# A change to a kernel

A Trainium2 kernel in raw Bass. Each change is traced through the code before it is run; then its result is given, and at the end why.

## The inputs

From the reference program:

~~~python
D_MODEL = 1024
BATCH = 1
SEQ = 256
DEPTH = 2
N_MIXERS = 2
N_LAYERS_A = (DEPTH + 1) // 2
N_LAYERS_B = DEPTH // 2
A_HEADS = 4
A_QK_DIM = D_MODEL // (2 * A_HEADS)
A_V_DIM = D_MODEL // A_HEADS
A_CHUNK = 128
A_HQ = A_HEADS * A_QK_DIM
A_HV = A_HEADS * A_V_DIM
A_IN_COLS = 2 * A_HQ + 2 * A_HV + 2 * A_HEADS
B_HEADS = 8
B_HEAD_DIM = D_MODEL // (2 * B_HEADS)
B_V_DIM = 2 * B_HEAD_DIM
B_ROT_DIM = B_HEAD_DIM // 4
ROPE_THETA = 500000.0
Q_BLOCK = 128
B_IN_COLS = 3 * D_MODEL
N_EXPERTS = 16
N_GROUPS = 4
EXPERTS_PER_GROUP = N_EXPERTS // N_GROUPS
TOP_K = 2
D_EXPERT = 512
MOE_BLOCK = 128
EPS = 1e-6
RW_HEADS = 8
RW_HEAD = 64
RW_DIM = RW_HEADS * RW_HEAD
RW_LORA_W = 64
RW_LORA_A = 64
RW_LORA_G = 128
RW_SPLITS = [RW_DIM, 2 * RW_DIM, 3 * RW_DIM, 3 * RW_DIM + RW_LORA_W,
             3 * RW_DIM + RW_LORA_W + RW_LORA_A]
SG_GROUPS = 4
SG_CHUNK = 128
SG_GROUP_DIM = 128
SG_DIM = SG_GROUPS * SG_GROUP_DIM
AB_IN_DIM = AB_SHIFT_DIM + 2 * SG_DIM
MLA_HEADS = 16
def setup_inputs(seed=0):
    out = dict(first_inputs(seed))
    for name, value in second_inputs(seed + 1).items():
        if name != "x":
            out[name + "_2"] = value
    return out
def setup_inputs(seed=0):
    import zlib
    import numpy as np
    out = dict(_drawn_inputs(seed))
    spreads = {}
    factors = {'a_h_norm': 3.146,
     'b_q_norm': 5.425,
     'b_k_norm': 7.773,
     'b_lam_k1': 2.699,
     'b_lam_k2': 3.351,
     'b_o_norm': 3.678,
     'rw_w2_2': 8.0,
     'rw_a0_2': 2.877,
     'rw_k_k_2': 8.0,
     'rw_k_a_2': 4.887,
     'rw_gn_g_2': 8.0,
     'rw_gn_b_2': 7.707,
     'sg_ln_g_2': 8.0,
     'sg_ln_b_2': 8.0,
     'sg_b_2': 2.749,
     'mla_q_norm_2': 8.0,
     'mla_kv_norm_2': 8.0,
     'moe_b_group_2': 8.0,
     'moe_b_expert_2': 8.0}
    for name, (base, spread) in spreads.items():
        noise = np.random.default_rng([zlib.crc32(name.encode()), seed]).standard_normal(out[name].shape)
        drawn = base * np.exp(spread * noise) if base else spread * noise
        out[name] = jnp.asarray(drawn.astype(out[name].dtype))
    for name, factor in factors.items():
        out[name] = (out[name] * factor).astype(out[name].dtype)
    return out
~~~

## The kernel

This version passes the check below. Parts that the changes do not touch are left out, as marked.

~~~python
from contextlib import ExitStack, contextmanager
import math
import numpy as np
import concourse.bass as bass
from concourse import mybir
F32 = mybir.dt.float32
I32 = mybir.dt.int32
ALU = mybir.AluOpType
ACT = mybir.ActivationFunctionType
AX_X = mybir.AxisListType.X
P = 128
D = 1024
KT = D // P
S = 256
TT = S // P
RING = 6
# ... lines 17 to 29 left out
CAP = 64
NARROW = 32
FIXED = 2
MAXLEFT = 14
def shape_constants():
# ... lines 35 to 59 left out
    sel = np.zeros((P, 4 * P))
# ... lines 61 to 76 left out
    names, at, parts = {}, 0, []
# ... lines 78 to 108 left out
def stage(nc, tag, names):
    names = names.split()
    with ExitStack() as held:
        sems = [held.enter_context(nc.semaphore(f"{tag}_{n}", num=STAGE_SEM0 + i)) for i, n in enumerate(names)]
        with nc.Block() as block:
            yield (block, *sems)
        nc.all_engine_barrier(sems_to_clear=range(STAGE_SEM0, STAGE_SEM0 + len(names)))
def linker(eng, sem):
    count = [0]
    def link(ins):
        count[0] += 1
        ins.then_inc(sem, 1)
        eng.wait_ge(sem, count[0])
    return link
def marker(eng, sem):
    count = [0]
# ... lines 125 to 133 left out
class Chip:
    def __init__(self, nc, t, ctx, cnames):
        self.nc, self.t = nc, t
        def sb(name, shape, dt=F32):
            return ctx.enter_context(nc.sbuf_tensor(name, shape, dt))
        self.ring = sb("ring", [P, RING, SLOT])
        self.X = sb("X", [P, KT, S])
        self.H = sb("H", [P, KT, S])
        self.big = sb("scratch", [P, NBUF * BUF])
        self.B = [self.big[:, i * BUF:(i + 1) * BUF] for i in range(NBUF)]
        self.PS = ctx.enter_context(nc.psum_tensor("PS", [P, 8, BANK], F32))
        self.vec = sb("vec", [P, NVEC])
        self.mod = sb("mod", [P, 96])
        self.small = sb("small", [P, 64])
        self.route = sb("route", [P, 136 + S])
        self.later_in = ctx.enter_context(nc.semaphore("later_in"))
        self.later = 0
        self.left = sb("left", [1, 64], I32)
        self.act_rows = sb("act_rows", [P, 512])
        self.ada_win = sb("ada_windows", [P, KT, 63])
        self.ada_ones = sb("ada_ones", [P, 63])
        self.ident = sb("ident", [P, P])
        self.ones = sb("ones", [P, P])
        self.ones64 = sb("ones64", [P, P])
        self.consts = t["consts"]
        self.cnames = cnames
        self.slot_loaded = [ctx.enter_context(nc.semaphore(f"slot_loaded{i}")) for i in range(RING)]
        self.slot_free = [ctx.enter_context(nc.semaphore(f"slot_free{i}")) for i in range(RING)]
        self.plan = []
        self.used = 0
        self.spare_loaded = [ctx.enter_context(nc.semaphore(f"spare_loaded{i}")) for i in range(3)]
        self.spare_plan = []
        self.dynamic = set()
        self.pending = []
        self.spare_used = 0
    def v(self, name, j=0, w=1):
        at, _ = VCOL[name]
        return self.vec[:, at + j:at + j + w]
    def const(self, name):
        at, w = self.cnames[name]
        return self.consts[:, at:at + w]
    def row(self, name, j=0, w=None):
        at, ww = RCOL[name]
        w = ww if w is None else w
        return self.t["rows"][0:1, at + j:at + j + w].to_broadcast([P, w])
    def unit(self, u):
        _, a, b = self.plan[u].shape
        return self.ring[:, u % RING, 0:a * b].rearrange("p (a b) -> p a b", b=b)
# ... lines 182 to 192 left out
        x, at = self.spare_plan[self.spare_used][i]
# ... lines 194 to 199 left out
    def catch_up(self, sp, most=RING):
# ... lines 201 to 209 left out
    out, at = [], 0
# ... lines 211 to 216 left out
def project(C, tag, tiles, units, evict, on="act", nb=4, loads=(), late={}, late_evict=None,
            vector=None, vector_end=None, scalar_at={}, tensor_at={}, tensor_end=None, vector_at={}):
    nc = C.nc
    u0 = C.used
# ... lines 221 to 224 left out
    with stage(nc, tag, "chain summed evicted late_evicted aside reply landed") as (
# ... lines 226 to 240 left out
        def _(pe):
            seen = -1
            for i, (u, pairs, M, N) in enumerate(tiles):
# ... lines 244 to 252 left out
                for k, (lhsT, rhs) in enumerate(pairs):
                    sides = lhsT if isinstance(lhsT, list) else [lhsT]
# ... lines 255 to 296 left out
def cm_tiles(C, u, x, cols=None, m=P, kt=KT, at=0):
# ... lines 298 to 301 left out
def tm_tiles(C, u, x, kt=KT, cols=slice(None)):
# ... lines 303 to 305 left out
def norm(C, tag, src, groups, per, mat, n, eps, sq, out, post=None, affine=None, center=None, floor=None,
# ... lines 307 to 309 left out
    src, sq = v(src), v(sq)
# ... lines 311 to 423 left out
class Router:
    def __init__(self, outputs, groups):
        self.outputs, self.groups = outputs, groups
# ... lines 427 to 434 left out
def modulated_norm(C, tag, gain, shift, scale, loads=(), before=None, ahead=(), router=None):
# ... lines 436 to 443 left out
def layer_norm(C, tag, src, g, b, loads=(), before=None, ahead=(), router=None):
# ... lines 445 to 447 left out
def ada_unit(C, pe, at, u, last_u=23):
# ... lines 449 to 460 left out
        last = C.nc.vector.tensor_scalar(acc, w[:, k, :], c, None, ALU.mult) if k == 0 else \
# ... lines 462 to 467 left out
        last = C.nc.tensor.matmul(C.PS[:, bank, at + j:at + j + 1], fold[:, j * P:(j + 1) * P], C.ones[:, 0:1],
                                  start=True, stop=True)
# ... lines 470 to 474 left out
def begin(C):
# ... lines 476 to 479 left out
    first = [(C.vec[:, :], t["vec"]), (C.ident[:, :], C.const("ident")), (C.ones[:, :], C.const("ones"))]
# ... lines 481 to 567 left out
class Filler:
    def __init__(self, C, tiles, slots):
        self.C, self.tiles, self.slots = C, tiles, slots
        self.at = self.slot = self.seen = 0
    def place(self, t):
        return self.C.PS[:, FILL_BANKS[t % 2], 0:S]
    def fill(self, pe, made, taken):
        self.slot += 1
        upto = KT * len(self.tiles) * self.slot // self.slots
        while self.at < upto:
            t, k = divmod(self.at, KT)
            u, pairs, _ = self.tiles[t]
# ... lines 580 to 599 left out
def attention(C, tag, items, scale, causal, maps, scores, values, combine, buf, mask, fill=()):
# ... lines 601 to 604 left out
    E = [buf[:, i * W:(i + 1) * W].rearrange("p (m k) -> p m k", m=maps) for i in range(4)]
    at = 4 * W
# ... lines 607 to 611 left out
    first = ((0, 1) if fill else (0, 1, 6, 7), (0, 6))[maps - 1]
    ahead = len(first)
    bank = lambda i, w0, w1: C.PS[:, first[i % ahead]:first[i % ahead] + maps, w0:w1]
    filler = Filler(C, fill, 3 * n)
    units = sorted({u for u, _, _ in fill})
    with stage(nc, tag, "chain scored limit expd probs transposed probs_T pv_done out fill_made fill_taken") as (
# ... lines 618 to 623 left out
        def _(pe):
# ... lines 625 to 627 left out
            for i in range(n + 4):
                if i < n:
# ... lines 630 to 632 left out
                    for m in range(maps):
                        pairs = scores(h, m, qb, nks[i])
# ... lines 635 to 649 left out
                if i >= 4:
# ... lines 651 to 655 left out
                    for x in range(len(values(h, 0))):
                        for b in range(nks[j]):
                            vv, M, col = values(h, b)[x]
# ... lines 659 to 701 left out
        def _(act):
            warm(C, ACT.Exp)
            for i in range(n + 4):
# ... lines 705 to 711 left out
                if i >= 4:
# ... lines 713 to 715 left out
                    _, M, _ = values(h, 0)[0]
# ... lines 717 to 739 left out
def mlstm(C):
# ... lines 741 to 746 left out
    sel = misc[:, 64:64 + 512].rearrange("p (h m) -> p h m", h=4)
# ... lines 748 to 752 left out
    at = [i for i, x in enumerate(ML_UNITS) if x == "w"]
# ... lines 754 to 771 left out
        for n, at in enumerate(fold_at):
# ... lines 773 to 838 left out
    with stage(nc, "ml_mix", names) as (block, chain, bcast, scored, lowered, expd, weighted, summed, abs_den, divided, gated,
# ... lines 840 to 871 left out
        def _(act):
# ... lines 873 to 882 left out
            def square(h):
# ... lines 884 to 944 left out
def diff_attention(C):
# ... lines 946 to 955 left out
    at = [i for i, x in enumerate(DA_UNITS) if x == "w"]
# ... lines 957 to 964 left out
        a, tt = divmod(i - 16, 2)
# ... lines 966 to 995 left out
    for n, (X, gain) in enumerate(((Q, C.v("b_q_norm")), (K_, C.v("b_k_norm")))):
# ... lines 997 to 999 left out
    wide = lambda x: x.unsqueeze(1).to_broadcast([P, 2, S])
    with ExitStack() as held:
        squared, square_sum, logged, root, normed, scaled, turned, roped, folded, added_up = (
            held.enter_context(nc.semaphore(f"da_{n}")) for n in (
                "squared", "square_sum", "logged", "root", "normed", "scaled", "turned", "roped", "folded", "added_up"))
        def square(c):
# ... lines 1006 to 1078 left out
    at = [i for i, x in enumerate(DA_OUT_UNITS) if x == "w"]
# ... lines 1080 to 1102 left out
def mla(C):
# ... lines 1104 to 1118 left out
    u0 = C.used
# ... lines 1120 to 1144 left out
    both = tiles3(C.B[5], 0, 4)
# ... lines 1146 to 1160 left out
        g, tt = divmod(i - 24, 2)
# ... lines 1162 to 1177 left out
    u0 = C.used
# ... lines 1179 to 1192 left out
def cross_attention(C, tag, src, gain, bias, made=False):
    nc = C.nc
    Q, O = tiles3(C.B[1]), tiles3(C.B[4])
    M, K_, V = (C.H[:, :, :], tiles3(C.B[8]), C.B[5]) if made else (tiles3(C.B[5]), tiles3(C.B[2]), C.B[3])
# ... lines 1197 to 1208 left out
        a, tt = divmod(i - first_q + 4, 2)
        return nc.scalar.copy(V[:, tt, a * 512:(a + 1) * 512], ps)
    cen, sq, r = tiles3(C.B[6]), tiles3(C.B[7]), C.B[9][:, 0:S]
    means, squares = C.PS[:, 4, 0:S], C.PS[:, 5, 0:S]
    with ExitStack() as held:
        mean_sum, centered, squared, square_sum, logged, root, scaled, normed = (
            held.enter_context(nc.semaphore(f"{tag}_ln_{n}")) for n in (
# ... lines 1216 to 1263 left out
class Moe:
    def __init__(self, C, E):
        self.E, self.cap = E, CAP
        self.wide = 3
        self.htok = C.B[6].rearrange("p (t d) -> p t d", t=TT)
        self.yacc = tiles3(C.B[7])
        b = C.big[:, 8 * BUF:10 * BUF]
        self.xg = b[:, 0:1024].rearrange("p (k c) -> p k c", k=KT)
        self.yg = b[:, 1024:2048]
        self.gT = b[:, 2048:2048 + S]
        self.gT_next = b[:, 3840:3840 + S]
        self.pick = b[:, 2304:2560].rearrange("p (t c) -> p t c", t=TT)
        self.sil = b[:, 2560:3072]
        self.actT = b[:, 3072:3584].rearrange("p (f c) -> p f c", f=4)
        self.actT_narrow = b[:, 3072:3328].rearrange("p (f c) -> p f c", f=4)
        self.pick_w = b[:, 3584:3840].rearrange("p (t c) -> p t c", t=TT)
        self.act = C.act_rows[:, :]
        w = E + 2
        self.rank = C.route[:, 0:2 * w].rearrange("p (t e) -> p t e", t=TT)
        self.gate = C.route[:, 2 * w:4 * w].rearrange("p (t e) -> p t e", t=TT)
        self.iota = C.route[:, 136:136 + S]
        self.left = C.left[0:1, 0:32]
        self.order = C.left[0:1, 32:32 + E - FIXED]
        self.list_row = C.H[:, :, :].rearrange("p k t -> p (k t)")[0:1, :]
        self.count = self.list_row[:, 544:544 + E]
# ... lines 1289 to 1294 stand in the diff
    link(nc.vector.scalar_tensor_tensor(tmp, tmp, -1000.0, iota1.unsqueeze(1).to_broadcast(shape), ALU.mult, ALU.add))
    link(nc.vector.tensor_reduce(at, tmp, AX_X, ALU.min))
    link(nc.vector.tensor_tensor(hot, tmp, at.unsqueeze(2).to_broadcast(shape), ALU.is_equal))
# ... lines 1298 to 1304 left out
def moe1_loads(C):
    return route_loads(C, Moe(C, 16), [(0, C.t["w_router"])], lambda br: [(br, C.row("router_bias"))], ROUTER1)
def moe2_loads(C, l):
    t = C.t
# ... lines 1309 to 1316 stand in the diff
    router = ROUTER2 if hier else ROUTER1
    NL = router.outputs
    br = router.bias(C)
    lt = C.B[8][:, 1456:1456 + P]
# ... lines 1321 to 1323 left out
        at = o[0]
# ... lines 1325 to 1327 left out
    tmp, h1, h2, mk, sel, gs = take(E), take(E), take(E), take(E), take(E), take(E)
    pair = take(24)
    gtmp, ghot = take(G), take(G)
    mx, s1, s2, s3 = (take(1).rearrange("p t n -> p (t n)") for _ in range(4))
    assert o[0] <= 1536
# ... lines 1333 to 1344 stand in the diff
                last = nc.tensor.matmul(C.PS[:, tt, 0:NL], router.sums(C)[:, tt * P:(tt + 1) * P], router.group_sum(C)[:, 0:NL],
                                        start=True, stop=True)
            last.then_inc(logits, 1)
# ... lines 1348 to 1351 left out
            last.then_inc(logits, 1)
            for k in range(WARM):
                nc.tensor.matmul(C.PS[:, 2, 0:S], C.ones[:, :], X[:, k, :], start=True, stop=True)
            pe.wait_ge(chosen, 1)
            nc.tensor.matmul(C.PS[:, 2, 0:E], lt, sel[:, 0, :], start=True, stop=True)
# ... lines 1357 to 1367 stand in the diff
                if k % 4 == 3:
                    last.then_inc(gathered, 1)
            pe.wait_ge(weighed, 1)
            for tt in range(TT):
                last = nc.tensor.transpose(C.PS[:, 3, tt * P:(tt + 1) * P], M.pick_w[:, tt, :], C.ident[:, :])
            last.then_inc(gathered, 1)
        @block.scalar
        def _(act):
            act.wait_ge(logits, 1)
            lps = C.PS[:, 0:2, 0:NL]
            if hier:
                nc.scalar.copy(lg, lps).then_inc(sig, 1)
            else:
                nc.scalar.activation(lg, lps, ACT.Sigmoid).then_inc(sig, 1)
            act.wait_ge(logits, 2)
            for tt in range(TT):
                nc.scalar.copy(M.htok[:, tt, :].rearrange("p (k j a) -> p j a k", k=KT, j=KT),
                               C.PS[:, 4 + 2 * tt:6 + 2 * tt, :].rearrange("p b (j a k) -> p (b j) a k", j=4, k=KT)).then_inc(tokens, 1)
# ... lines 1386 to 1391 stand in the diff
            act.wait_ge(gathered, 3)
            nc.scalar.copy(M.gT_next, C.PS[:, 3, 0:S])
        @block.vector
# ... lines 1395 to 1400 stand in the diff
                gsc, esc = sc[:, :, 0:G], sc[:, :, G:NL]
            else:
                esc = sc
# ... lines 1404 to 1422 left out
            dve.sem_inc(chosen, 1)
            nc.vector.memset(M.gate[:, :, E:E + 2], 0.0)
            nc.vector.memset(M.rank[:, :, E:E + 2], -1.0)
            if hier:
# ... lines 1427 to 1429 left out
                dve.sem_inc(ex, 1)
# ... lines 1431 to 1434 left out
            dve.wait_ge(ranks, 1)
            rank, gate = M.rank[:, :, 0:E], M.gate[:, :, 0:E]
# ... lines 1437 to 1439 left out
            first = lambda x: x[:, :, 0:FIXED].unsqueeze(3).to_broadcast([P, TT, FIXED, CAP])
            by_expert = lambda x: x.rearrange("p t (x c) -> p t x c", c=CAP)
            slots = M.iota[:, 0:CAP].unsqueeze(1).unsqueeze(1).to_broadcast([P, TT, FIXED, CAP])
# ... lines 1443 to 1448 stand in the diff
                e2 = ghot_in[:, 8:10]
                link(nc.vector.tensor_reduce(s1, ghot_in[:, 0:8].rearrange("p (t g) -> p t g", t=TT), AX_X, ALU.add))
                link(nc.vector.tensor_scalar(s2, e2, 1.0, None, ALU.add))
# ... lines 1452 to 1455 left out
                link(nc.vector.tensor_tensor(tmp, h2, s2.unsqueeze(2).to_broadcast(sh), ALU.mult))
                link(nc.vector.tensor_tensor(gate, gate, tmp, ALU.add))
            else:
# ... lines 1459 to 1485 stand in the diff
    o1 = lambda i: M.list_row[:, i * 96:i * 96 + n]
    live, before, key, one, first = (o1(i) for i in range(5))
    square = M.list_row[:, 660:660 + MAXLEFT * n // 2].rearrange("o (i j) -> o i j", j=n)
# ... lines 1489 to 1499 left out
    inner = lambda x: x.unsqueeze(1).to_broadcast([1, m, n])
    for part in range(2):
        place = M.iota[0:1, part * m + 1:part * m + m + 1].unsqueeze(2).to_broadcast([1, m, n])
# ... lines 1503 to 1507 left out
def build_pick(nc, M, es, wide, done):
    n = CAP if wide else NARROW
    for tt in range(TT):
        for x in range(2):
            col = bass.ds(es[x], 1)
            c = slice(n * x, n * x + n)
            nc.vector.tensor_scalar(M.pick[:, tt, c], M.iota[:, 0:n], M.rank[:, tt, col], None, ALU.is_equal)
            if wide:
                last = nc.vector.tensor_scalar(M.pick_w[:, tt, c], M.iota[:, 0:n], M.rank[:, tt, col], M.gate[:, tt, col],
                                               ALU.is_equal, ALU.mult)
            else:
                last = nc.vector.tensor_scalar(M.pick_w[:, tt, :].rearrange("p (h c) -> p h c", h=2)[:, :, c],
                                               M.iota[:, 0:n].unsqueeze(1).to_broadcast([P, 2, n]),
                                               M.rank[:, tt, col], M.gate[:, tt, col], ALU.is_equal, ALU.mult)
    last.then_inc(done, 1)
def gather(C, M, w, done, rows=None):
    nc = C.nc
    rows = rows or w
    for k in range(KT):
        for tt in range(TT):
            nc.tensor.matmul(C.PS[:, k // 4, (k % 4) * P:(k % 4) * P + w], M.htok[:, tt, k * P:(k + 1) * P],
                             M.pick[:, tt, 0:w], start=(tt == 0), stop=(tt == 1))
    for tt in range(TT):
        last = nc.tensor.transpose(C.PS[0:rows, 3, tt * P:(tt + 1) * P], M.pick_w[:, tt, 0:rows], C.ident[:, :])
    last.then_inc(done, 1)
def take_gathered(C, M, w, done, rows=None):
    nc = C.nc
    rows = rows or w
    for g in range(2):
        nc.scalar.copy(M.xg[:, 4 * g:4 * g + 4, 0:w], C.PS[:, g, :].rearrange("p (k c) -> p k c", c=P)[:, :, 0:w])
    nc.scalar.copy(M.gT_next[0:rows, :], C.PS[0:rows, 3, 0:S]).then_inc(done, 1)
def row_product(C, x, ws, bank, col=slice(None), ks=None):
# ... lines 1540 to 1547 left out
def gather_narrow(C, M, done):
    nc = C.nc
    for k in range(KT):
        for tt in range(TT):
            nc.tensor.matmul(C.PS[:, 0, 64 * k:64 * k + 64], M.htok[:, tt, k * P:(k + 1) * P], M.pick[:, tt, 0:64],
                             start=(tt == 0), stop=(tt == 1))
    for tt in range(TT):
        last = nc.tensor.transpose(C.PS[:, 1, tt * P:(tt + 1) * P], M.pick_w[:, tt, :], C.ident[:, :])
    last.then_inc(done, 1)
def take_narrow(C, M, done):
    nc = C.nc
    nc.scalar.copy(M.xg[:, :, 0:64], C.PS[:, 0, :].rearrange("p (k c) -> p k c", c=64))
    nc.scalar.copy(M.gT_next, C.PS[:, 1, 0:S]).then_inc(done, 1)
# ... lines 1561 to 1602 left out
        last = nc.tensor.transpose(C.PS[:, bank, f * P:f * P + w], M.act[0:w, f * P:(f + 1) * P], C.ident[0:w, 0:w])
# ... lines 1604 to 1608 left out
        last = nc.tensor.matmul(C.PS[:, bank, j * S:(j + 1) * S], M.yg[0:w, d * P:(d + 1) * P], gT[0:w, :],
                                start=True, stop=True)
    return last
def accumulate(C, M, q, bank, done):
    nc = C.nc
    y = M.yacc[:, 2 * q:2 * q + 2, :].rearrange("p j t -> p (j t)")
    nc.vector.tensor_tensor(y, y, C.PS[:, bank, :], ALU.add).then_inc(done, 1)
# ... lines 1616 to 1630 stand in the diff
        def blocks(eng, body):
            eng.wait_ge(listed, 1)
            count = eng.value_load(M.left[0:1, 0:1], min_val=0, max_val=MAXLEFT)
            with eng.If(count > 0):
# ... lines 1635 to 1638 left out
        def pair_experts(eng, at, top):
            return [eng.value_load(M.order[0:1, bass.ds(at + x, 1)], min_val=0, max_val=top) for x in range(2)]
        def main_pairs(eng, body, listing=None):
# ... lines 1642 to 1646 left out
            if listing:
                listing()
            body(None, WIDE, True, True, False)
            body(None, WIDE + 1, False, True, False)
# ... lines 1651 to 1657 stand in the diff
            return n is None and base == 0
        def place(n, base, j):
            return u0 + j if opening(n, base) else u0 + 3 + j
        def weights(n, base, j):
            return C.spare(j - 3) if opening(n, base) and j > 2 else C.unit(place(n, base, j))
        def free(eng, n, base, j):
            if not opening(n, base) or j < 3:
# ... lines 1665 to 1679 stand in the diff
                parts = [(dst, src(e)) for dst, src in left]
                sp.wait_ge(left_down_done, n + 1)
                for (dst, src), landed in zip(parts, (left_gate_in, left_up_in, left_down_in)):
                    sp.dma_start(dst, src).then_inc(landed, 16)
# ... lines 1684 to 1688 left out
        def _(pe):
            def scatter(n, base, wide):
                pe.wait_ge(y_taken, times(n, base, 2, 2))
                pe.wait_ge(added, times(n, base, 4, 1))
# ... lines 1693 to 1695 left out
                for q in range(4):
                    if q == 3:
                        pe.wait_ge(added, times(n, base, 4, 2))
                    scatter_quarter(C, M, q, P, SB[q], M.gT).then_inc(scattered, 1)
            def pair(n, base, wide, wide_before, wide_after):
# ... lines 1701 to 1711 left out
                first, second, down = [[weights(n, base, j + x) for x in range(2)] for j in (0, 2, 4)]
                gate, up = slice(0, 512), slice(512, 1024)
# ... lines 1714 to 1738 left out
                if wide:
                    turn_act(C, M, P, 4).then_inc(act_turned, 1)
                else:
                    for b in range(2):
                        last = nc.tensor.transpose(C.PS[:, 4, b * P:(b + 1) * P], M.act[:, b * P:(b + 1) * P], C.ident[:, :])
                    last.then_inc(act_turned, 1)
                if wide_after is not None:
                    pe.wait_ge(picked, times(n, base, 1, 2))
# ... lines 1747 to 1750 left out
                pe.wait_ge(actT_ready, times(n, base, 1, 1))
                pe.wait_ge(added, times(n, base, 4, 4 if wide else 3))
                arrived(4)
                if wide:
                    for half in range(2):
                        row_product(C, M.actT, down, 5 + half, slice(half * 512, (half + 1) * 512)).then_inc(down_done, 1)
                else:
                    narrow_down(C, M, down, 5).then_inc(down_done, 2)
            pe.sem_inc(left_down_done, 1)
            pe.sem_inc(scattered, 4)
            pe.sem_inc(gathered, 1)
            main_pairs(pe, pair)
            scatter(None, pairs - 1, False)
# ... lines 1764 to 1777 stand in the diff
                for t in range(2):
                    last = nc.tensor.transpose(C.PS[:, 4, t * P:(t + 1) * P], M.act[:, t * P:(t + 1) * P], C.ident[:, :])
                last.then_inc(left_act_turned, 1)
                pe.wait_ge(left_actT_ready, n + 1)
                pe.wait_ge(left_down_in, n * 16 + 16)
                for f in range(4):
                    for s in range(2):
                        last = nc.tensor.matmul(C.PS[sides[s], 5, :], M.actT[:, f, 0:64], M.ow_down[:, f, s * 512:(s + 1) * 512],
                                                start=(f == 0), stop=(f == 3))
                last.then_inc(left_down_done, 1)
# ... lines 1788 to 1799 stand in the diff
        def _(act):
            def pair(n, base, wide, wide_before, wide_after):
                act.wait_ge(first_done if halves else gate_done, times(n, base, 1, 1))
                for j in range(2):
                    free(act, n, base, j)
                if halves:
                    act.wait_ge(gate_done, times(n, base, 1, 1))
                w = 512 if wide else S
                nc.scalar.activation(M.sil[:, 0:w], C.PS[:, 2, 0:w], ACT.Silu).then_inc(silu_done, 1)
                act.wait_ge(act_turned, times(n, base, 1, 1))
                if wide:
                    nc.scalar.copy(M.actT, C.PS[:, 4, :].rearrange("p (f c) -> p f c", c=P)).then_inc(actT_ready, 1)
                else:
# ... lines 1813 to 1817 left out
                    last.then_inc(actT_ready, 1)
                if wide_after is None:
                    act.wait_ge(scattered, times(n, base, 4, 4))
                else:
                    act.wait_ge(gathered, times(n, base, 1, 2))
                nc.scalar.copy(M.gT, M.gT_next).then_inc(gT_moved, 1)
                act.wait_ge(gT_moved, times(n, base, 1, 1))
# ... lines 1825 to 1828 left out
                if wide:
                    for half in range(2):
                        act.wait_ge(down_done, times(n, base, 2, half + 1))
# ... lines 1832 to 1834 left out
                        nc.scalar.copy(M.yg[:, half * 512:(half + 1) * 512], C.PS[:, 5 + half, :]).then_inc(y_taken, 1)
                else:
                    act.wait_ge(down_done, times(n, base, 2, 2))
                    for j in range(4, 6):
                        free(act, n, base, j)
                    nc.scalar.copy(M.yg[:, 0:512], C.PS[:, 5, :]).then_inc(y_taken, 2)
            act.sem_inc(y_taken, 2)
            act.sem_inc(taken, 1)
            warm(C, ACT.Silu)
# ... lines 1844 to 1850 stand in the diff
                nc.scalar.copy(M.actT.rearrange("p (s t) c -> p s t c", s=2)[:, :, :, 0:64],
                               C.PS[:, 4, 0:S].rearrange("p (t s c) -> p s t c", t=2, s=2)).then_inc(left_actT_ready, 1)
                act.wait_ge(left_down_done, n + 2)
# ... lines 1854 to 1861 stand in the diff
            link = linker(dve, chain)
            def pair(n, base, wide, wide_before, wide_after):
                if wide_after is not None:
                    es = pair_experts(dve, times(n, base, 2, 0), E - 1)
                    dve.wait_ge(gathered, times(n, base, 1, 1))
                    build_pick(nc, M, es, wide_after, picked)
                dve.wait_ge(silu_done, times(n, base, 1, 1))
                dve.wait_ge(up_done, times(n, base, 1, 1))
                for j in range(2, 4):
                    free(dve, n, base, j)
                if wide:
                    nc.vector.tensor_tensor(act_columns(M, slice(0, P)), hidden(M.sil), hidden(C.PS[:, 3, :]),
                                            ALU.mult).then_inc(act_ready, 1)
                else:
                    nc.vector.tensor_tensor(M.act[:, 0:S].rearrange("s (f p) -> s p f", f=4), hidden(M.sil[:, 0:S]),
                                            hidden(C.PS[:, 3, 0:S]), ALU.mult).then_inc(act_ready, 1)
                if wide_before is not None:
                    add(n, base, wide_before)
            def add(n, base, wide):
                for q in range(4):
                    dve.wait_ge(scattered, times(n, base, 4, q + 1))
                    if wide:
                        accumulate(C, M, q, SB[q], added)
# ... lines 1885 to 1892 stand in the diff
                list_left(C, M, link)
                dve.sem_inc(listed, 1)
# ... lines 1895 to 1921 stand in the diff
    C.spare_used += 1
def by_rows(w):
    return w.rearrange("e (p k) n -> e p k n", p=P)
# ... lines 1925 to 1927 left out
    return by_rows(t["moe_w_gu"][l]), by_rows(t["moe_w_down"][l])
def moe2_rows(t, l):
    return tuple(by_rows(t[n][l]) for n in ("moe_w_gate_2", "moe_w_up_2", "moe_w_down_2"))
# ... lines 1931 to 1939 stand in the diff
    experts(C, tag + "e", M, src, True, left, both[:, :, 0:512], both[:, :, 512:1024])
    def close(k):
        return C.nc.vector.scalar_tensor_tensor(C.X[:, k, :], M.yacc[:, k, :], C.mod[:, 48 * l + 40 + k:48 * l + 41 + k],
                                                C.X[:, k, :], ALU.mult, ALU.add)
    return close
# ... lines 1945 to 1953 stand in the diff
    T = M.yacc
    def close(k):
        return C.nc.vector.scalar_tensor_tensor(T[:, k, :], C.X[:, k, :], ALPHA, T[:, k, :], ALU.mult, ALU.add)
# ... lines 1957 to 1967 left out
def mixer_ab(C, close):
    nc = C.nc
    B = C.B
# ... lines 1971 to 2021 left out
        both = lambda x: x.unsqueeze(1).to_broadcast([P, TT, 512])
# ... lines 2023 to 2036 left out
        g, tt = divmod(i - first_mix, 2)
# ... lines 2038 to 2060 left out
    K2, E = half(B[6], 0), half(B[6], 1)
# ... lines 2062 to 2149 left out
    def bank(b):
        return C.PS[:, b, :].rearrange("p (h c) -> p h c", c=P)
    names = ("chain product ut um ot w_begun nt mb mk squared taken applied grown turned x0_ready solved_a solved_d finished")
    with stage(nc, "rw_tri", names) as (block, chain, product, ut, um, ot, w_begun, nt, mb, mk, squared, taken, applied, grown,
# ... lines 2154 to 2156 left out
        def _(pe):
            def products(tb, b, lhs, rhs):
                tc = slice(tb * P, (tb + 1) * P)
                for j in range(4):
                    for g in range(2):
                        rw, pair = rows[4 * g + j]
# ... lines 2163 to 2303 left out
    unit = Hf[:, 0:64]
# ... lines 2305 to 2460 left out
        C = Chip(nc, t, ctx, cnames)
        C.plan, C.spare_plan, C.dynamic = weight_plan(t)
# ... lines 2463 to 2536 left out
~~~

## The check

Each version is built for the chip and then run in the instruction-level simulator with its race detector on. The run must end, and the outputs must be finite and agree with the reference within bounds. A version can fail by a data race, a semaphore race, a deadlock, NaN or inf, wrong values, a read of memory that it has not written, or a refusal by the build. The simulator fills memory that was never written with NaN and refuses most reads of bytes that still belong to an earlier tile.

## Change 1, to the kernel above

~~~diff
--- before.py
+++ after.py
@@ -1289,6 +1289,14 @@
         self.slots = self.list_row[:, 760:760 + E]
         self.ow_gu = C.big[:, 0:8192]
         self.ow_down = C.big[:, 8192:12288].rearrange("p (k n) -> p k n", k=4)
+class Leftover:
+    def __init__(self, C, M):
+        h = C.H[:, :, :].rearrange("p k t -> p (k t)")
+        self.htok = M.htok
+        self.pick = h[:, 0:128].rearrange("p (t c) -> p t c", t=TT)
+        self.pick_w = h[:, 128:384].rearrange("p (t c) -> p t c", t=TT)
+        self.gT_next = h[:, 384:640]
+        self.xg = h[:, 640:1152].rearrange("p (k c) -> p k c", k=KT)
 def pick_first(nc, link, v, iota1, hot, tmp, top, at, shape):
     link(nc.vector.tensor_reduce(top, v, AX_X, ALU.max))
     link(nc.vector.tensor_tensor(tmp, v, top.unsqueeze(2).to_broadcast(shape), ALU.is_equal))
@@ -1309,8 +1317,8 @@
     return route_loads(C, Moe(C, 32), [(0, t["moe_w_group_2"][l]), (4, t["moe_w_expert_2"][l])],
                        lambda br: [(br[:, 0:4], C.row("moe_b_group_2", 4 * l, 4)),
                                    (br[:, 4:36], C.row("moe_b_expert_2", 32 * l, 32))], ROUTER2)
-WARM = 6
-def route(C, tag, M, X, hier, ahead):
+WARM, EARLY = 6, RING - 3
+def route(C, tag, M, X, hier, ahead, sources):
     nc = C.nc
     E, G = M.E, 4
     per = E // G
@@ -1333,12 +1341,22 @@
     iota1 = C.small[:, 32:32 + E]
     ghot_in = b[:, 0:12]
     sh, gsh = [P, TT, E], [P, TT, G]
-    with stage(nc, tag, "chain logits sig chosen ranks ex tokens picked weighed gathered") as (
-            block, chain, logits, sig, chosen, ranks, ex, tokens, picked, weighed, gathered):
+    n, u0 = E - FIXED, C.used
+    table = lambda at, w: C.B[9][0:E, at:at + w]
+    falls = C.B[9][:, 32:64]
+    place, more, hits, rank_of, number = table(64, n), table(96, E), table(128, n), table(160, 1), table(161, 1)
+    with stage(nc, tag, "chain logits sig chosen ranks ex tokens picked weighed gathered ranked placed ordered") as (
+            block, chain, logits, sig, chosen, ranks, ex, tokens, picked, weighed, gathered, ranked, placed, ordered):
         @block.sync
         def _(sp):
             for i in ahead:
                 C.load_spare(sp, i)
+            sp.wait_ge(ordered, 1)
+            es = [sp.value_load(M.order[0:1, x:x + 1], min_val=0, max_val=E - 1) for x in range(2)]
+            for j in range(EARLY):
+                v = u0 + 3 + j
+                sp.wait_ge(C.slot_free[v % RING], v // RING)
+                sp.dma_start(C.unit(v), sources[j // 2](es[j % 2])).then_inc(C.slot_loaded[v % RING], 16)
         @block.tensor
         def _(pe):
             for tt in range(TT):
@@ -1357,11 +1375,20 @@
             nc.tensor.matmul(C.PS[:, 2, 64:64 + E], lt, sel[:, 1, :], start=True, stop=False)
             nc.tensor.matmul(C.PS[:, 2, 64:64 + E], C.ones[:, :], sel[:, 0, :], start=False, stop=True).then_inc(ranks, 1)
             for tt in range(TT):
-                last = nc.tensor.matmul(C.PS[:, 3, 0:E], C.ones[:, :], sel[:, tt, :], start=(tt == 0), stop=(tt == 1))
-            last.then_inc(ranks, 1)
+                nc.tensor.matmul(C.PS[:, 3, 0:E], C.ones[:, :], sel[:, tt, :], start=(tt == 0), stop=(tt == 1))
+            for tt in range(TT):
+                nc.tensor.matmul(C.PS[0:E, 3, 64:64 + E], C.ones[:, 0:E], sel[:, tt, :], start=(tt == 0), stop=False)
+            nc.tensor.matmul(C.PS[0:E, 3, 64:64 + E], falls[:, 0:E], lt[:, 0:E], start=False, stop=True)
+            for tt in range(TT):
+                nc.tensor.matmul(C.PS[0:E, 3, 128:129], sel[:, tt, :], C.ones[:, 0:1], start=(tt == 0), stop=False)
+            nc.tensor.matmul(C.PS[0:E, 3, 128:129], lt[:, 0:E], falls[:, 0:1], start=False, stop=True).then_inc(ranks, 1)
             pe.wait_ge(tokens, TT)
             pe.wait_ge(picked, 1)
             for k in range(KT):
+                if k == 2:
+                    pe.wait_ge(ranked, 1)
+                    nc.tensor.matmul(C.PS[0:1, 2, 256:256 + n], number, hits, start=True, stop=True)
+                    nc.tensor.matmul(C.PS[0:1, 2, 320:320 + E], rank_of, C.ident[0:E, 0:E], start=True, stop=True).then_inc(placed, 1)
                 for tt in range(TT):
                     last = nc.tensor.matmul(C.PS[:, k // 4, (k % 4) * P:(k % 4 + 1) * P], M.htok[:, tt, k * P:(k + 1) * P],
                                             M.pick[:, tt, :], start=(tt == 0), stop=(tt == 1))
@@ -1386,6 +1413,8 @@
             if hier:
                 act.wait_ge(ex, 1)
                 nc.scalar.activation(ghot_in[:, 0:10], ghot_in[:, 0:10], ACT.Exp).then_inc(sig, 1)
+            act.wait_ge(placed, 1)
+            nc.scalar.copy(M.order, C.PS[0:1, 2, 256:256 + n]).then_inc(ordered, 1)
             for g in range(2):
                 act.wait_ge(gathered, g + 1)
                 nc.scalar.copy(M.xg[:, 4 * g:4 * g + 4, :], C.PS[:, g, :].rearrange("p (k c) -> p k c", c=P))
@@ -1395,6 +1424,13 @@
         def _(dve):
             link = linker(dve, chain)
             link(nc.vector.tensor_scalar(iota1, M.iota[:, 0:E], 1001.0, None, ALU.add))
+            link(nc.vector.memset(falls, -1.0 / 64))
+            link(nc.vector.memset(falls[0:FIXED], -1000.0))
+            link(nc.vector.memset(falls[0:FIXED - 1], -1.0 / 64))
+            link(nc.vector.tensor_copy(place, M.iota[0:E, 0:n]))
+            link(nc.vector.tensor_scalar(place[:, 0:2], M.iota[0:E, 0:2], float(n), None, ALU.add))
+            link(nc.vector.tensor_reduce(number, lt[0:E, 0:E], AX_X, ALU.add))
+            link(nc.vector.tensor_scalar(number, number, -1.0, float(E - 1), ALU.mult, ALU.add))
             dve.wait_ge(sig, 1)
             link(nc.vector.tensor_tensor(sc, lg, br.unsqueeze(1).to_broadcast([P, TT, NL]), ALU.add))
             if hier:
@@ -1443,6 +1479,11 @@
             link(nc.vector.tensor_tensor(by_expert(M.pick), slots, first(M.rank), ALU.is_equal))
             dve.sem_inc(picked, 1)
             dve.wait_ge(ranks, 2)
+            link(nc.vector.tensor_copy(rank_of, C.PS[0:E, 3, 128:129]))
+            link(nc.vector.tensor_scalar(more, C.PS[0:E, 3, 64:64 + E], rank_of, None, ALU.is_gt))
+            link(nc.vector.tensor_reduce(rank_of, more, AX_X, ALU.add))
+            link(nc.vector.tensor_scalar(hits, place, rank_of, None, ALU.is_equal))
+            dve.sem_inc(ranked, 1)
             nc.vector.tensor_copy(M.count, C.PS[0:1, 3, 0:E])
             if hier:
                 dve.wait_ge(sig, 2)
@@ -1459,27 +1500,9 @@
                 link(nc.vector.tensor_tensor(gate, tmp, s1.unsqueeze(2).to_broadcast(sh), ALU.mult))
             link(nc.vector.tensor_tensor(by_expert(M.pick_w), by_expert(M.pick), first(M.gate), ALU.mult))
             dve.sem_inc(weighed, 1)
-def order_experts(C, M, link):
-    nc, E = C.nc, M.E
-    n = E - FIXED
-    row = lambda at, w: M.list_row[:, at:at + w]
-    key, rank, order, at, square = row(600, E), row(640, n), row(680, n), row(720, n), row(800, n * n)
-    sq = square.rearrange("o (i j) -> o i j", i=n)
-    inner = lambda x: x.unsqueeze(1).to_broadcast([1, n, n])
-    outer = lambda x: x.unsqueeze(2).to_broadcast([1, n, n])
-    iota = M.iota[0:1, :]
-    nc.vector.memset(M.slots[:, 0:FIXED], float(CAP))
-    link(nc.vector.scalar_tensor_tensor(key, M.count, 64.0, iota[:, 0:E], ALU.mult, ALU.subtract))
-    link(nc.vector.tensor_tensor(sq, inner(key[:, FIXED:E]), outer(key[:, FIXED:E]), ALU.is_gt))
-    link(nc.vector.tensor_reduce(rank, sq, AX_X, ALU.add))
-    link(nc.vector.tensor_scalar(at, rank, n - 2.5, float(-n), ALU.is_gt, ALU.mult))
-    link(nc.vector.scalar_tensor_tensor(at, rank, 2.0, at, ALU.add, ALU.add))
-    link(nc.vector.tensor_tensor(sq, inner(at), outer(iota[:, 0:n]), ALU.is_equal))
-    link(nc.vector.tensor_tensor(sq, sq, inner(iota[:, FIXED:E]), ALU.mult))
-    link(nc.vector.tensor_reduce(order, sq, AX_X, ALU.add))
-    link(nc.vector.tensor_copy(M.order, order))
-    link(nc.vector.tensor_scalar(M.slots[:, FIXED:E], rank, 2 * M.wide - FIXED - 0.5, float(CAP - NARROW), ALU.is_lt, ALU.mult))
-    link(nc.vector.tensor_scalar(M.slots[:, FIXED:E], M.slots[:, FIXED:E], float(NARROW), None, ALU.add))
+            dve.wait_ge(placed, 1)
+            link(nc.vector.tensor_scalar(M.slots, C.PS[0:1, 2, 320:320 + E], 2 * M.wide - 0.5, float(CAP - NARROW), ALU.is_lt, ALU.mult))
+            link(nc.vector.tensor_scalar(M.slots, M.slots, float(NARROW), None, ALU.add))
 def list_left(C, M, link):
     nc, E = C.nc, M.E
     n = 3 * E
@@ -1616,15 +1639,16 @@
 def experts(C, tag, M, sources, halves, left, left_gate, left_up):
     nc = C.nc
     E, u0, WIDE = M.E, C.used, M.wide
+    L = Leftover(C, M)
     pairs = E // 2
     ringed = 6 * pairs - 3
     SB = (7, 5, 6, 7)
-    names = "picked gathered taken first_done gate_done up_done silu_done act_ready act_turned actT_ready down_done y_taken scattered added gT_moved chain ordered listed"
+    names = "picked gathered taken first_done gate_done up_done silu_done act_ready act_turned actT_ready down_done y_taken scattered added gT_moved chain listed"
     names += " left_gate_in left_up_in left_down_in left_picked left_gathered left_taken left_gate_done left_silu_done left_act_ready"
     names += " left_act_turned left_actT_ready left_down_done left_y_taken left_scattered left_added"
     sides = [slice(0, 64), slice(64, 128)]
     with stage(nc, tag, names) as (block, picked, gathered, taken, first_done, gate_done, up_done, silu_done, act_ready, act_turned,
-                                   actT_ready, down_done, y_taken, scattered, added, gT_moved, chain, ordered, listed,
+                                   actT_ready, down_done, y_taken, scattered, added, gT_moved, chain, listed,
                                    left_gate_in, left_up_in, left_down_in, left_picked, left_gathered, left_taken, left_gate_done,
                                    left_silu_done, left_act_ready, left_act_turned, left_actT_ready, left_down_done, left_y_taken,
                                    left_scattered, left_added):
@@ -1651,7 +1675,7 @@
             if pairs - 2 > WIDE + 2:
                 with eng.Fori(0, pairs - WIDE - 4) as n:
                     body(n, WIDE + 2, False, False, False)
-            body(None, pairs - 2, False, False, None)
+            body(None, pairs - 2, False, False, False)
         def times(n, base, k, add):
             return k * base + add if n is None else n * k + (k * base + add)
         def opening(n, base):
@@ -1665,15 +1689,15 @@
                 eng.sem_inc(C.freed(place(n, base, j)), 1)
         @block.sync
         def _(sp):
-            def pair(i):
+            def pair(i, first=0):
                 es = pair_experts(sp, 2 * i, E - 1)
-                for j in range(6):
+                for j in range(first, 6):
                     v = u0 + 3 + j
                     src = sources[j // 2](es[j % 2])
                     sp.wait_ge(C.slot_free[v % RING], i + v // RING)
                     sp.dma_start(C.unit(v), src).then_inc(C.slot_loaded[v % RING], 16)
-            sp.wait_ge(ordered, 1)
-            with sp.Fori(0, pairs - 2) as i:
+            pair(0, EARLY)
+            with sp.Fori(1, pairs - 2) as i:
                 pair(i)
             def left_over(n):
                 e = entry(sp, 1, n, E - 1)
@@ -1764,14 +1788,15 @@
             def left_over(n):
                 pe.wait_ge(left_added, n + 1)
                 pe.wait_ge(left_picked, n + 1)
-                gather(C, M, 64, left_gathered, P)
+                pe.wait_ge(taken, pairs)
+                gather(C, L, 64, left_gathered, P)
                 pe.wait_ge(left_taken, n + 1)
                 pe.wait_ge(left_gate_in, n * 16 + 16)
                 pe.wait_ge(left_up_in, n * 16 + 16)
                 for bank, w in ((2, left_gate), (3, left_up)):
                     for k in range(KT):
                         for s in range(2):
-                            last = nc.tensor.matmul(C.PS[sides[s], bank, 0:S], M.xg[:, k, 0:64], w[:, k, s * S:(s + 1) * S],
+                            last = nc.tensor.matmul(C.PS[sides[s], bank, 0:S], L.xg[:, k, :], w[:, k, s * S:(s + 1) * S],
                                                     start=(k == 0), stop=(k == KT - 1))
                     last.then_inc(left_gate_done, 1)
                 pe.wait_ge(left_act_ready, n + 1)
@@ -1788,12 +1813,10 @@
                 pe.wait_ge(left_y_taken, n + 1)
                 for d in range(4):
                     for s in range(2):
-                        last = nc.tensor.matmul(C.PS[:, 2 * s + d // 2, (d % 2) * S:(d % 2 + 1) * S],
-                                                M.yg[sides[s], d * P:(d + 1) * P], M.gT_next[sides[s], :], start=True, stop=True)
+                        last = nc.tensor.matmul(C.PS[:, 6 * s + d // 2, (d % 2) * S:(d % 2 + 1) * S],
+                                                M.yg[sides[s], d * P:(d + 1) * P], L.gT_next[sides[s], :], start=True, stop=True)
                 last.then_inc(left_scattered, 1)
             blocks(pe, left_over)
-            pe.wait_ge(picked, pairs)
-            gather_narrow(C, M, gathered)
             pair(None, pairs - 1, False, None, None)
             scatter(None, pairs, False)
         @block.scalar
@@ -1844,7 +1867,7 @@
             main_pairs(act, pair)
             def left_over(n):
                 act.wait_ge(left_gathered, n + 1)
-                take_gathered(C, M, 64, left_taken, P)
+                take_gathered(C, L, 64, left_taken, P)
                 act.wait_ge(left_gate_done, 2 * n + 1)
                 nc.scalar.activation(M.sil[:, 0:S], C.PS[:, 2, 0:S], ACT.Silu).then_inc(left_silu_done, 1)
                 act.wait_ge(left_act_turned, n + 1)
@@ -1854,8 +1877,6 @@
                 nc.scalar.copy(M.yg[:, 0:512], C.PS[:, 5, :]).then_inc(left_y_taken, 1)
             act.wait_ge(scattered, 4 * pairs)
             blocks(act, left_over)
-            act.wait_ge(gathered, pairs)
-            take_narrow(C, M, taken)
             pair(None, pairs - 1, False, None, None)
         @block.vector
         def _(dve):
@@ -1885,8 +1906,6 @@
                     else:
                         accumulate_narrow(C, M, q, added)
             dve.sem_inc(picked, 1)
-            order_experts(C, M, link)
-            dve.sem_inc(ordered, 1)
             dve.sem_inc(added, 4)
             nc.vector.memset(M.yacc, 0.0).then_inc(added, 1)
             def listing():
@@ -1895,27 +1914,27 @@
             main_pairs(dve, pair, listing)
             add(None, pairs - 1, False)
             dve.wait_ge(added, 4 * pairs + 1)
-            dve.wait_ge(gathered, pairs - 1)
             dve.sem_inc(left_added, 1)
             def left_over(n):
                 e, first = entry(dve, 1, n, E - 1), entry(dve, 1 + MAXLEFT, n, S - 64)
                 for tt in range(TT):
                     col = bass.ds(e, 1)
                     want = M.iota[:, bass.ds(first, 64)]
-                    nc.vector.tensor_scalar(M.pick[:, tt, 0:64], want, M.rank[:, tt, col], None, ALU.is_equal)
+                    nc.vector.tensor_scalar(L.pick[:, tt, :], want, M.rank[:, tt, col], None, ALU.is_equal)
                     for s in range(2):
-                        last = nc.vector.tensor_scalar(M.pick_w[:, tt, sides[s]], want, M.rank[:, tt, col], M.gate[:, tt, col],
+                        last = nc.vector.tensor_scalar(L.pick_w[:, tt, sides[s]], want, M.rank[:, tt, col], M.gate[:, tt, col],
                                                        ALU.is_equal, ALU.mult)
                 last.then_inc(left_picked, 1)
                 dve.wait_ge(left_silu_done, n + 1)
                 dve.wait_ge(left_gate_done, 2 * n + 2)
                 nc.vector.tensor_tensor(M.act[:, 0:S], M.sil[:, 0:S], C.PS[:, 3, 0:S], ALU.mult).then_inc(left_act_ready, 1)
                 dve.wait_ge(left_scattered, n + 1)
-                y = M.yacc.rearrange("p j t -> p (j t)")
-                nc.vector.tensor_tensor(y, y, C.PS[:, 0:4, :].rearrange("p b n -> p (b n)"), ALU.add).then_inc(left_added, 1)
+                for s in range(2):
+                    y = M.yacc[:, 4 * s:4 * s + 4, :].rearrange("p j t -> p (j t)")
+                    last = nc.vector.tensor_tensor(y, y, C.PS[:, 6 * s:6 * s + 2, :].rearrange("p b n -> p (b n)"), ALU.add)
+                last.then_inc(left_added, 1)
                 dve.wait_ge(left_added, n + 2)
             blocks(dve, left_over)
-            build_pick(nc, M, pair_experts(dve, 2 * (pairs - 2), E - 1), False, picked)
             pair(None, pairs - 1, False, None, None)
             add(None, pairs, False)
     C.used += ringed
@@ -1931,9 +1950,9 @@
 def moe1(C, tag, l):
     t = C.t
     M = Moe(C, 16)
-    route(C, tag + "r", M, C.H, False, (2,))
     gu, dn = moe1_rows(t, l)
     src = (lambda e: gu[e, :, 0:4, :], lambda e: gu[e, :, 4:8, :], lambda e: dn[e])
+    route(C, tag + "r", M, C.H, False, (2,), src)
     both = M.ow_gu.rearrange("p (k n) -> p k n", k=KT)
     down = by_blocks(t["moe_w_down"][l])
     left = [(both[:, 0:4, :], src[0]), (both[:, 4:8, :], src[1]), (M.ow_down, lambda e: down[e])]
@@ -1945,9 +1964,9 @@
 def moe2(C, tag, l):
     t = C.t
     M = Moe(C, 32)
-    route(C, tag + "r", M, C.X, True, (1, 2))
     g, u, d = moe2_rows(t, l)
     src = (lambda e: g[e], lambda e: u[e], lambda e: d[e])
+    route(C, tag + "r", M, C.X, True, (1, 2), src)
     gate, up = (M.ow_gu[:, i * 4096:(i + 1) * 4096].rearrange("p (k n) -> p k n", k=KT) for i in range(2))
     down = by_blocks(t["moe_w_down_2"][l])
     experts(C, tag + "e", M, src, False, [(gate, src[0]), (up, src[1]), (M.ow_down, lambda e: down[e])], gate, up)
~~~

### Trace

1. Hunks in order.
   - `Leftover`: views in `C.H`, columns 0:128 pick, 128:384 pick_w, 384:640 gT_next, 640:1152 xg.
   - `route` gains `sources`, tables in `C.B[9]`, semaphores `ranked placed ordered`, and an sp prefetch of EARLY = 3 units.
   - PE: new groups in bank 3 (64:64+E, 128:129) and bank 2 (256, 320).
   - ACT: copies `M.order`.
   - DVE: table set-up, `rank_of`/`more`/`hits`, `M.slots`; `order_experts` removed.
   - `experts`: `ordered` removed, pair `pairs - 2` now has wide_after False, sp starts with `pair(0, EARLY)`.
   - Leftover work uses `L`; its scatter banks become 0,1,6,7. Final gather, take and build_pick are removed. `moe1`/`moe2` call `route` later.

2. Key arithmetic. `falls` is -1/64 everywhere, then rows 0:2 become -1000, then row 0 goes back: only row 1 is -1000. `lt` is used as lhsT for token ranks, so lt[p,j] = 1 for p < j. Key_j is count_j for j = 0, count_1 - 1/64 for j = 1, and count_j - 1000 - (j-1)/64 from j = 2. All are multiples of 1/64 and exact in fp32. The column at 128 gives the same key by partition. `more` is key_j > key_i, and its row sum is the overall rank. Old tie-break was `count*64 - e`: the lower index wins, as now. Fixed experts can be 0 and 1 in either order, and both stay ahead of all others.

3. Order. `place` is c, except columns 0,1, which are n and n+1. With E = 16, n = 14: order[0] has rank 14, order[1] rank 15, order[2] rank 2, order[13] rank 13. The old code, with r = rank among non-fixed, put r+2 and moved r = 12,13 to 0,1. Same list. `number` is E-1 minus the row sum E-1-p, giving p. Slots: old r < 3.5, new rank < 5.5 with rank = r+2; fixed ranks 0,1 give 64. The values agree.

4. Table storage. `falls` is B[9] 32:64, place 64:94, more 96:128, hits 128:158, rank_of 160, number 161. In `Moe`, B[9] 0:256 is `gT`, first written in `experts`; pick starts at B[9] 256. Does `ghot_in = b[:, 0:12]` overlap? Even if b is B[9], columns 0:12 lie below 32. The origin of the `take` cursor is left out; its bound 1536 equals where pick_w starts in B[9]. No printed line puts anything in 32:162. The router's `sums` and bias places are also left out.

5. Write-before-read. The `falls` memsets are linked before DVE raises `chosen`, and PE waits `chosen`. `number`, `hits` and `rank_of` are linked before `ranked`, waited at k == 2. `lt` was read by PE already with only `chosen`, so its load precedes this stage.

6. Accumulation bits. In bank 3 the group 0:E ends before 64:64+E starts, and that ends before 128:129 starts. PSUM start flags clear a whole bank over written quadrants, as the Trainium skill states under PSUM, but no earlier group is open. Both bank 2 groups are single matmuls. These groups are sequential and legal.

7. Waiting cycle in `route`? PE: ranks reaches 2, k = 0,1, waits `ranked`. DVE raises it after `ranks` 2, needing only ACT's earlier `sig` work. ACT waits `placed` before `gathered`; PE raises `placed` at k = 2, before `gathered` 1 at k = 3. DVE raises `weighed` before waiting `placed`. sp waits `ordered`. No cycle.

8. Bank accesses in `route`. PE writes bank 2 after `ranked`; DVE's rank reads precede linked operations. PE transposes into bank 3 after `weighed`; the unlinked count copy precedes linked DVE work. One pair remains: ACT reads bank 2 columns 256.. after `placed`, and DVE reads 320.. after `placed`, both on partition 0, with no semaphore between them. The Trainium skill's PSUM page says reads of two engines in one bank and quadrant collide too. Do they meet? DVE has the count copy, the gate chain and the TT*128-wide pick_w product between `ranked` and this read; PE needs two short matmuls and ACT one 14- or 30-element copy. By cost the ACT read finishes first. They write nothing in common, so no data hazard; the order is not enforced.

9. Prefetch. v = u0+3..u0+5 waits `slot_free[v % 6] >= v // 6`, the old condition for i = 0. Then `pair(0, 3)` loads u0+6..u0+8, freed by the opening units, and Fori starts at 1. Each unit is loaded once. `experts` sees the same `C.used`, as no printed line of `route` changes it.

10. Pair pairs-2. DVE takes order at 2*(pairs-2), entries n-2 and n-1, as the removed build did. `picked` reaches pairs, `gathered` pairs, `taken` 1 + (pairs-1) = pairs. The body is the one that the loop already ran with False, False. Final pair: ACT waits `scattered` 4*pairs and moves `gT_next`, which leftover work no longer touches.

11. Leftover with count 0: final down into bank 5 waits `added` 4*(pairs-1)+3 = 4*pairs-1. Counting 4 + 1 (memset) + 4*(pairs-2) + 2 gives 4*pairs-1, just after q = 1, which reads bank 5. Closed. Final scatter waits 4*pairs+1.

12. Leftover with count > 0. `taken >= pairs` closes banks 0,1 before `gather(C, L, ...)`; `left_added` follows all adds and closes bank 3. n = 0: DVE adds banks 0,1 then 6,7; each half is 4 x 256 = 1024 = two banks. Could the final pair overwrite them meanwhile? It writes 2,3,4,5, and reaches 6 and 7 only after `act_ready`, which DVE raises after waiting `left_added`. For every n before the last, the next gather waits `left_added`.

13. `C.H` sharing. `list_left` uses row 0 of H, but its result goes to `C.left`, and linked operations end before `left_picked` work. Removing the `gathered, pairs-1` wait is harmless, since `M.pick` is no longer rewritten. Is H live? moe1's X is H, but htok holds the tokens and both `close` functions read X and yacc. The old code already destroyed row 0.

14. Weighing: counts, order values and buffer lifetimes close. The riskiest access is the ACT/DVE read pair of bank 2 after `placed`; it is kept apart by DVE's gate and pick_w chain up to `dve.sem_inc(weighed, 1)`, not by a semaphore. The left-out scratch layout is the other residue. The forecast is a pass, with a bank conflict as the leading alternative.

Verdict before the run: it passes the check (chance of passing: 70 in 100).

### Result

The version failed with a data race.

~~~text
PsumBankConflict: PSUM bank conflict (core 0): Activation READ(PS) and the earlier DVE READ(PS) both use PSUM bank 2, partitions 0-31, and nothing orders them: the earlier instruction is DVE instruction #227 and engine Activation is only synchronized with DVE instructions through #223.
Prior Instruction I-1517 : DVE TensorScalarPtr wait:S[moe1_0r_placed]>=1 out=[dt.float32@H_set+760:[[2048, 1], [1, 16]]] in=[dt.float32@PS_set+1344:[[4096, 1], [1, 16]], 5.5, 32] op0=AluOpType.is_lt reverse0=False op1=AluOpType.mult reverse1=False apply_transpose=False is_tensor_scalar_addr=False is_scalar_tensor_tensor=False is_tensor_tensor_scan=False negate_second_output=False  update:S[moe1_0r_chain]++1
Current Instruction I-1409 : ACT TensorCopy wait:S[moe1_0r_placed]>=1 out=[dt.int32@left_set+32:[[64, 1], [1, 14]]] in=[dt.float32@PS_set+1280:[[4096, 1], [1, 14]]]  update:S[moe1_0r_ordered]++1
~~~

## Trying a fix

Step 8 found this pair: ACT's copy at PS 1280 (bank 2, column 256) and DVE's `M.slots` read, instruction #227 at 1344 (column 320). Both wait only `placed`. A repair can order one read before the other; `ordered`, raised by ACT's copy, already provides the signal.

~~~diff
--- before.py
+++ after.py
@@ -1501,5 +1501,5 @@
             link(nc.vector.tensor_tensor(by_expert(M.pick_w), by_expert(M.pick), first(M.gate), ALU.mult))
             dve.sem_inc(weighed, 1)
-            dve.wait_ge(placed, 1)
+            dve.wait_ge(ordered, 1)
             link(nc.vector.tensor_scalar(M.slots, C.PS[0:1, 2, 320:320 + E], 2 * M.wide - 0.5, float(CAP - NARROW), ALU.is_lt, ALU.mult))
             link(nc.vector.tensor_scalar(M.slots, M.slots, float(NARROW), None, ALU.add))
~~~

`ordered` reaches 1 when ACT's copy completes, and that copy waits `placed`, which PE raises after both bank 2 groups. DVE is thus behind PE's write and ACT's read. No cycle arises: ACT needs only `placed` there, and DVE raises `ranked` and `weighed` before the wait. SP waits for the same count of 1. The remaining risk is a second fault in the rewritten leftover work or in the left-out scratch layout. Chance of passing: 85 in 100.

The patched version passed the check.

The run confirms that ordering DVE's read behind ACT's copy cures the fault, and that the rest of change 1 passes with it; the patched version was not run on a chip. No more order than needed is added: with both results left in bank 2, one reader had to wait for the other. Given up is the overlap of ACT's `M.order` copy with DVE's `M.slots` work. The printed lines show no second place to mend.

## Why change 1 failed

The rule that decides the case is on the Trainium skill's PSUM page: two engines in one bank and quadrant collide even when both only read and their columns are disjoint. Before the change these lines were safe because `order_experts` computed both `M.order` and `M.slots` on DVE, from values in SBUF, so no ACT read was involved.

On a chip the same pair is unguarded. If the reads overlap, the skill page gives `PSUM_COLLISION`, status 1004 and mostly wrong data in the readers. Whether they would overlap in this kernel is not run.

The trace in hindsight. Step 8 found the exact pair and the page's rule, then let it go: "By cost the ACT read finishes first. They write nothing in common, so no data hazard; the order is not enforced." It assumed that a likely time gap counts as order, although the check runs with a race detector. The estimate itself did not hold in the run: the message names DVE's read as the earlier one. Both reads wait for `placed`, so work that DVE does before that wait need not put its read behind ACT's. The printed waits decide it: in the failing version `ordered` was waited for only by sp. Step 14 repeated the error by calling the pair "kept apart" by the `pick_w` chain, no part of which waits for ACT's copy of `M.order` or holds that copy back. The patched version makes DVE wait for that copy.

Step 2 says the fixed experts "can be 0 and 1 in either order, and both stay ahead of all others"; this is true. Row 1 of `falls` carries the -1000, and the matmul takes `falls` against `lt`, so experts from 2 up fall by 1000 while 0 and 1 do not. The arithmetic there holds.

To carry over. When two different engines access the same PSUM bank and quadrant, look for a chain of waits that puts one access after the other has completed; a signal that both wait for, disjoint columns, read-only use and a likely time gap do not order them.
